# A change to a kernel

A Trainium2 kernel in raw Bass. Each change is traced through the code before it is run; then its result is given, and at the end why.

## The inputs

From the reference program:

~~~python
D_MODEL = 1024
BATCH = 1
SEQ = 256
DEPTH = 1
CHUNK = 64
N_META = 16
HEAD_DIM = 64
Q_BLOCK = 128
POOL_WINDOWS = (2, 4, 8, 16)
N_POOL_GROUPS = 4
POOL_WIDTH = D_MODEL // 4
POOL_GROUP = POOL_WIDTH // N_POOL_GROUPS
FOX_HEADS = (3 * D_MODEL // 8) // HEAD_DIM
FOX_WIDTH = FOX_HEADS * HEAD_DIM
SB_HEADS = (3 * D_MODEL // 8) // HEAD_DIM
SB_WIDTH = SB_HEADS * HEAD_DIM
MIX_WIDTH = POOL_WIDTH + FOX_WIDTH + SB_WIDTH
IN_WIDTH = POOL_WIDTH + 3 * FOX_WIDTH + FOX_HEADS + 3 * SB_WIDTH
IN_SPLITS = (
    POOL_WIDTH,
    POOL_WIDTH + FOX_WIDTH,
    POOL_WIDTH + 2 * FOX_WIDTH,
    POOL_WIDTH + 3 * FOX_WIDTH,
    POOL_WIDTH + 3 * FOX_WIDTH + FOX_HEADS,
    POOL_WIDTH + 3 * FOX_WIDTH + FOX_HEADS + SB_WIDTH,
    POOL_WIDTH + 3 * FOX_WIDTH + FOX_HEADS + 2 * SB_WIDTH,
)
D_FF = ((8 * D_MODEL // 3 + 255) // 256) * 256
EPS = 1e-6
DEPTH_2 = 2
D_FF_2 = 4 * D_MODEL
CONV_CH = D_MODEL // 2
CONV_WIDTH = 31
ATTN_HEAD_DIM = 64
MOBA_BLOCK = 256
def setup_inputs(seed=0):
    out = dict(first_inputs(seed))
    for name, value in second_inputs(seed + 1).items():
        if name != "x":
            out[name + "_2"] = value
    return out
def setup_inputs(seed=0):
    import zlib
    import numpy as np
    out = dict(_drawn_inputs(seed))
    spreads = {}
    factors = {'mix_norm_2': 2.914,
     'ab_ln_g_2': 13.902,
     'ab_ln_b_2': 29.233,
     'c_conv_b_2': 22.279,
     'c_b_r_2': 64.0,
     'c_b_i_2': 28.981,
     'mlp_norm_2': 5.035}
    for name, (base, spread) in spreads.items():
        noise = np.random.default_rng([zlib.crc32(name.encode()), seed]).standard_normal(out[name].shape)
        drawn = base * np.exp(spread * noise) if base else spread * noise
        out[name] = __import__('jax').numpy.asarray(drawn.astype(out[name].dtype))
    for name, factor in factors.items():
        out[name] = (out[name] * factor).astype(out[name].dtype)
    return out
~~~

## The kernel

This version passes the check below. Parts that the changes do not touch are left out, as marked.

~~~python
from contextlib import ExitStack
import concourse.bass as bass
from concourse import mybir
F32 = mybir.dt.float32
F32R = mybir.dt.float32r
ALU = mybir.AluOpType
ACT = mybir.ActivationFunctionType
AX = mybir.AxisListType.X
P = 128
DM = 1024
KC = DM // P
SEQ = 256
NMETA = 16
T1 = NMETA + SEQ
EPS = 1e-6
BIG = 1.0e30
FOX_HEADS = SB_HEADS = 6
HD = 64
QSCALE = HD ** -0.5
POOL_W = 256
FOX_W = FOX_HEADS * HD
# ... lines 22 to 29 stand in the diff
FF2 = 4096 // P
R = 4
LOOKAHEAD = R - 1
# ... lines 33 to 38 left out
MLP2 = IN2 + 20 + KC
IN3 = MLP2 + 2 * FF2
# ... lines 41 to 43 left out
EARLY = tuple(n + i for n in (IN1, MLP1, IN2, MLP2, IN3, MLP3) for i in range(2))
QF, KF, VF, PU, QS, KS, VS = 0, 3, 6, 9, 11, 14, 17
FOX_READY = 10
OUT1_STEP = {0: 0, 1: 1, 2: 2, 3: 3}
# ... lines 48 to 64 stand in the diff
E_MLP2 = E_IN2 + 20
E_IN3 = E_MLP2 + FF2
E_MLP3 = E_IN3 + 16
(ACC_OUT1, ACC_MLP1, ACC_OUT2, ACC_MLP2, ACC_OUT3, ACC_MLP3) = range(6)
(A_NORM1, A_MIX1, A_NORM2, A_MIX0, A_CAT2, A_MLP0, A_MIXC, A_LRU, A_MLPC) = range(9)
(F_MIX1, F_CAT2, F_CONV, F_LRU) = range(4)
(N_NORM1, N_NORM2, N_MIX0, N_MLP0, N_MIXC, N_MLPC, N_FINAL) = range(7)
RS0 = (0, 1, 2, 4, 5, 6, 7)
# ... lines 73 to 79 stand in the diff
GAIN = {N_NORM1: COL["norm1"], N_NORM2: COL["norm2"], N_MIX0: G_PROD, N_MLP0: COL["mlp_norm_2"],
        N_MIXC: COL["mix_norm_2"] + KC, N_MLPC: COL["mlp_norm_2"] + KC, N_FINAL: COL["final_norm_2"]}
SBQ = (0, 112, 240)
SBC = (0, 256, 400)
SBN = (256, 144, 16)
SBW = 416
FOX_U = 2 * FOX_HEADS
MOBA_U = 2 * MOBA_HEADS
FOX_N = (NMETA + P, NMETA + SEQ)
# ... lines 89 to 95 stand in the diff
        def sem(name):
            return ctx.enter_context(nc.semaphore(name))
        bank = [ctx.enter_context(nc.psum_tensor(f"bank{i}", [P, 512], F32)) for i in range(8)]
        gemm_bank = bank[0:2]
        acc_bank = bank[2:6]
        stat_bank = bank[6]
        aux_bank = bank[7]
# ... lines 103 to 108 left out
        af = sb("af", [P, KC, SEQ])
        ahi = sb("ahi", [P, KC, T1], F32R)
        alo = sb("alo", [P, KC, T1], F32R)
        sq = sb("sq", [P, KC, T1])
        gg = sb("gg", [P, KC])
        gmat = sb("gmat", [P, KC, P])
        std = sb("std", [P, T1])
        rstd = sb("rstd", [P, T1])
        r1 = sb("r1", [P, SEQ])
        proj = sb("proj", [P, 20, T1])
# ... lines 119 to 121 left out
        hidlo = sb("hidlo", [P, 2, SEQ], F32R)
        par = sb("par", [P, PAR_N + KC])
        fbias = sb("fbias", [FOX_HEADS, 1])
        poolw = sb("poolw", [P, 2, HD])
        ident = sb("ident", [P, P])
        ones = sb("ones", [P, P])
        block64 = sb("block64", [P, P])
        tri = sb("tri", [P, P])
# ... lines 130 to 147 stand in the diff
        rinv = sb("rinv", [P, 16])
        prob = sb("prob", [P, 3, T1])
        hidg = ssb[:, :, 0:SEQ]
# ... lines 151 to 165 stand in the diff
        gemm_evac, acc_ready, prod_ready = sem("gemm_evac"), sem("acc_ready"), sem("prod_ready")
        x_loaded = [sem(f"x_loaded{i}") for i in range(KC // 2)]
        par_loaded, small_loaded = sem("par_loaded"), sem("small_loaded")
        consts, gprod = sem("consts"), sem("gprod")
        h_ready, h_final = sem("h_ready"), sem("h_final")
        sq_ready, sum_ready, stat_ready, rstd_ready = sem("sq_ready"), sem("sum_ready"), sem("stat_ready"), sem("rstd_ready")
        var2_ready = sem("var2_ready")
        af_ready, ahi_ready, alo_ready = sem("af_ready"), sem("ahi_ready"), sem("alo_ready")
        act_hid, hid_hi, hid_lo = sem("act_hid"), sem("hid_hi"), sem("hid_lo")
        fl_x, fl_ln, cum_ready, cum_t = sem("fl_x"), sem("fl_ln"), sem("cum_ready"), sem("cum_t")
        vT, v_ready = sem("vT"), sem("v_ready")
        s_ready, s_biased, m_ready, p_ready = sem("s_ready"), sem("s_biased"), sem("m_ready"), sem("p_ready")
        p_normed, pT, pT_copied, o_ready = sem("p_normed"), sem("pT"), sem("pT_copied"), sem("o_ready")
        o_copied = sem("o_copied")
        z_ready, z_ln, l_ready, r_ready = sem("z_ready"), sem("z_ln"), sem("l_ready"), sem("r_ready")
# ... lines 181 to 187 stand in the diff
        lam_ln, lam_ready, tap0 = sem("lam_ln"), sem("lam_ready"), sem("tap0")
        lru_sum, lru_gate, lru_exp, lru_aa, lru_m2 = sem("lru_sum"), sem("lru_gate"), sem("lru_exp"), sem("lru_aa"), sem("lru_m2")
        lru_root, lru_gelu, lru_ix, pad0 = sem("lru_root"), sem("lru_gelu"), sem("lru_ix"), sem("pad0")
        dve_chain, act_chain, pool_chain = sem("dve_chain"), sem("act_chain"), sem("pool_chain")
        scaled, fin_ready, fin_pool, stored = sem("scaled"), sem("fin_ready"), sem("fin_pool"), sem("stored")
        gatew = vtok[:, :, :].rearrange("p a b -> p (a b)")[:, 0:2 * DM].rearrange("p (g c t) -> p g c t", g=2, c=KC)
        flat = proj[:, :, :].rearrange("p c t -> p (c t)")
        sb_v_bank = (gemm_bank[0], acc_bank[0], acc_bank[1])
        hsum = (gemm_bank[1], stat_bank)
        consts_done = 16
        def half(b, j):
            return b[:, SEQ * (j % 2):SEQ * (j % 2) + SEQ]
        block = ctx.enter_context(nc.Block())
        @block.sync
        def _(sp):
            for c in range(0, KC, 2):
                sp.dma_start(h[:, c:c + 2, :], xT[:, c:c + 2, :]).then_inc(x_loaded[c // 2], 16)
            for s in range(R):
                sp.dma_start(raw[:, s, :, :], slabs[s]).then_inc(raw_loaded[s], 16)
            with sp.Fori(1, NSLABS // R) as it:
                for s in range(R):
                    sp.wait_ge(lo_done, it * R + (s + 1 - R))
                    sp.dma_start(raw[:, s, :, :], slabs[it * R + s]).then_inc(raw_loaded[s], 16)
            for n in range(NSLABS // R * R, NSLABS):
                sp.wait_ge(lo_done, n + 1 - R)
                sp.dma_start(raw[:, n % R, :, :], slabs[n]).then_inc(raw_loaded[n % R], 16)
# ... lines 214 to 220 left out
        def _(pool):
            n = [0]
            def step(ins):
                n[0] += 1
                ins.then_inc(pool_chain, 1)
                pool.wait_ge(pool_chain, n[0])
# ... lines 227 to 229 left out
            def pair_sums(i, lo=NMETA):
                for j in range(KC // 2):
                    pool.wait_ge(sq_ready, KC * i + 2 * j + 2)
                    a, b = sq[:, 2 * j, lo:], sq[:, 2 * j + 1, lo:]
                    pool.tensor_tensor(t8[:, j, :] if i == N_MIX0 else a, a, b, ALU.add).then_inc(sum_ready, 1)
            pool.memset(ones[:, :], 1.0).then_inc(consts, 1)
# ... lines 236 to 249 left out
            select(fmask[:, :, :], ALU.is_ge, -BIG, NMETA, [[P, 2], [-1, T1]], 1)
            step(pool.memset(sbneg[:, :], 0.0))
            step(pool.memset(sbm[:, :], -1.0))
            for i in range(3):
                for buf, fill in ((sbneg, -BIG), (sbm, 0.0)):
                    select(buf[:, SBC[i]:SBC[i] + SBN[i]], ALU.is_gt, fill, NMETA + SBQ[i] - P * i,
                           [[1, SBN[i]]], -1)
# ... lines 257 to 262 stand in the diff
            step(pool.tensor_tensor(win[:, :, 1:], u_[:, :, 1:], u_[:, :, 0:T1 - 1], ALU.add))
            step(pool.tensor_tensor(win2[:, :, 3:], win[:, :, 3:], win[:, :, 1:T1 - 2], ALU.add))
# ... lines 265 to 289 stand in the diff
            pair_sums(N_MLP0)
            pair_sums(N_MIXC)
            for j in range(KC):
                pool.wait_ge(lru_gate, 2 * j + 2)
                pool.tensor_tensor(y[:, j, :], y[:, j, :], af[:, j, :], ALU.mult).then_inc(lru_ix, 1)
            for j in range(KC):
                pool.wait_ge(lru_exp, j + 1)
                pool.tensor_tensor(sq[:, j, NMETA:], proj[:, 8 + j, NMETA:], proj[:, 8 + j, NMETA:], ALU.mult).then_inc(lru_aa, 1)
            pair_sums(N_MLPC)
            pool.wait_ge(rstd_ready, RS0[N_FINAL] + 1)
            for k in range(FINAL_D, KC):
                pool.wait_ge(scaled, k + 1 - FINAL_D)
                pool.tensor_tensor(y[:, k, :], af[:, k, :], rstd[:, NMETA:], ALU.mult).then_inc(fin_pool, 1)
        @block.scalar
        def _(act):
# ... lines 305 to 309 left out
            act.dma_start(par[:, 0:PAR_N], par_in).then_inc(par_loaded, 16)
            act.dma_start(fbias[:, :], fbias_in).then_inc(small_loaded, 16)
            act.dma_start(poolw[:, :, :], poolw_in).then_inc(small_loaded, 16)
# ... lines 313 to 317 left out
            def split_ahead(n, q=0):
                if n not in EARLY and n + LOOKAHEAD < NSLABS:
                    split(n + LOOKAHEAD, q)
# ... lines 321 to 323 left out
            def residual_hi(i, lo=NMETA):
                for k in range(KC):
# ... lines 326 to 329 left out
                    if i < N_FINAL:
                        g = GAIN[i] + k
                        act.activation(ahi[:, k, lo:], h[:, k, lo:], ACT.Copy, scale=par[:, g:g + 1]).then_inc(ahi_ready, 1)
                    else:
                        act.activation(sq[:, k, lo:], h[:, k, lo:], ACT.Square).then_inc(sq_ready, 1)
            def squares(lo=NMETA):
                for k in range(0, KC, 2):
                    act.activation(sq[:, k:k + 2, lo:], h[:, k:k + 2, lo:], ACT.Square).then_inc(sq_ready, 2)
            def exp_ln_tables():
                act.add_instruction(mybir.InstLoadActFuncSet(name=nc.get_next_instruction_name(), act_func_set_id=6))
            def inverse_root(dst, tmp, src, n, least=eps):
                link(act.activation(tmp, src, ACT.Ln, bias=least[:, 0:1], scale=1.0 / n))
                return act.activation(dst, tmp, ACT.Exp, scale=-0.5)
# ... lines 343 to 350 stand in the diff
                act.activation(dst, src[0:m, 0:dst.shape[1]], ACT.Copy).then_inc(v_ready, 1)
            def head_factors(k, sums):
                first, last = sq[:, k:k + 2, NMETA:], sq[:, k + 2, NMETA:]
                inverse_root(first, first, sums[0][:, :].rearrange("p (a b) -> p a b", a=2), HD).then_inc(hstd, 1)
                inverse_root(last, last, sums[1][:, 0:SEQ], HD).then_inc(hstd, 1)
            def softmax_step(u, units, u0, keys, tiles, t_banks):
                if 2 <= u <= units + 1:
                    v = u - 2
                    act.wait_ge(pT, u0 + v + 1)
                    if v >= 2:
                        act.wait_ge(o_ready, u0 + v - 1)
                    full = P * sum(m == P for m in tiles[v % 2])
                    src = t_banks[v % len(t_banks)]
                    ins = act.activation(probT[:, v % 2, 0:full], src[:, 0:full], ACT.Copy)
                    if tiles[v % 2][-1] < P:
                        m = tiles[v % 2][-1]
                        ins = act.activation(probT[0:m, v % 2, full:full + P], src[0:m, full:full + P], ACT.Copy)
                    ins.then_inc(pT_copied, 1)
                if u < units:
                    act.wait_ge(m_ready, u0 + u + 1)
                    if u >= 3:
                        act.wait_ge(pT, u0 + u - 2)
                    n = keys[u % 2]
                    act.activation(prob[:, u % 3, 0:n], ssb[:, u % 2, 0:n], ACT.Exp, bias=nmax[:, u:u + 1],
                                   accum_out=rsum[:, u:u + 1]).then_inc(p_ready, 1)
# ... lines 376 to 407 left out
            for u in range(FOX_U + 3):
# ... lines 409 to 411 left out
                if u >= 6 and u % 4 == 2:
                    pair = u // 4 - 1
# ... lines 414 to 424 left out
            for i in range(SB_HEADS + 2):
# ... lines 426 to 431 left out
                if i >= 3 and i % 2:
                    pair = (i - 3) // 2
# ... lines 434 to 453 left out
            def swiglu(f, n, q=0):
                split_ahead(n, 3 * q)
                act.wait_ge(gemm_evac, E_MLP1 + 2 * f + 1 + 8 * q)
                act.activation(hid[:, f % 2, :], hidg[:, f % 2, :], ACT.Silu).then_inc(act_hid, 1)
                act.wait_ge(prod_ready, f + 1 + 4 * q)
                act.activation(hidhi[:, f % 2, :], hid2[:, f % 2, :], ACT.Copy).then_inc(hid_hi, 1)
# ... lines 460 to 470 left out
            squares()
            split_early(IN2)
            act.wait_ge(var2_ready, 1)
# ... lines 474 to 498 stand in the diff
                if u in IN2_STEP or u in OUT2_STEP:
                    split_ahead(n)
                    n += 1
                softmax_step(u, MOBA_U, FOX_U, MOBA_N, MOBA_TILES, [stat_bank])
                if u % 4 == 0 and u < MOBA_U:
                    pair = u // 4
                    act.wait_ge(vT, 7 + pair)
                    act.activation(vtok[:, 0:2, P * pair:P * pair + P],
                                   acc_bank[2][:, 0:2 * P].rearrange("p (g d) -> p g d", g=2), ACT.Copy).then_inc(v_ready, 1)
                if u >= 6 and u % 4 == 2:
                    pair = u // 4 - 1
                    act.wait_ge(o_ready, FOX_U + 4 * pair + 4)
# ... lines 511 to 534 stand in the diff
            act.activation(lam[:, 2, :], lam[:, 1, :], ACT.Ln, bias=1.0).then_inc(lam_ln, 1)
            residual_hi(N_MLP0)
            squares()
            split_early(MLP2)
            norm_factor(N_MLP0, stat_bank[:, 0:SEQ])
# ... lines 540 to 573 left out
            for i in range(2 * KC):
                if IN3 + i < OUT3 - 1:
                    split_ahead(IN3 + i)
                if i < KC:
                    w, b = COL["c_conv_w_2"] + KC * (LRU_T - 1) + i, COL["c_conv_b_2"] + i
                    act.wait_ge(gemm_evac, E_IN3 + i + 1)
                    act.activation(af[:, i, :], proj[:, 8 + i, NMETA:], ACT.Identity, scale=par[:, w:w + 1],
                                   bias=par[:, b:b + 1]).then_inc(tap0, 1)
# ... lines 582 to 610 left out
            for k in range(FINAL_D, KC):
                g = GAIN[N_FINAL] + k
                act.activation(af[:, k, :], h[:, k, NMETA:], ACT.Copy, scale=par[:, g:g + 1]).then_inc(scaled, 1)
            norm_factor(N_FINAL, stat_bank[:, 0:SEQ])
        @block.vector
        def _(dve):
# ... lines 617 to 625 left out
            def split_ahead(n, q=0):
                if n not in EARLY and n + LOOKAHEAD < NSLABS:
                    split(n + LOOKAHEAD, q)
# ... lines 629 to 636 stand in the diff
                g = GAIN[i] + k
                dve.wait_ge(ahi_ready, KC * s + k + 1)
                dve.scalar_tensor_tensor(alo[:, k, lo:], h[:, k, lo:], par[:, g:g + 1], ahi[:, k, lo:].bitcast(F32),
                                         ALU.mult, ALU.subtract).then_inc(alo_ready, 1)
# ... lines 641 to 651 left out
            def take(n, src, d, scale=1.0, lo=NMETA, ahead=True):
                dve.wait_ge(slab_used, n + 1)
                dve.scalar_tensor_tensor(proj[:, d, lo:], src[:, lo:T1], scale, rstd[:, lo:],
                                         ALU.mult, ALU.mult).then_inc(gemm_evac, 1)
                if ahead:
                    split_ahead(n)
            def softmax_step(u, units, u0, keys, biased, between=lambda: None):
                if u < units:
                    n = keys[u % 2]
                    dve.wait_ge(s_ready, u0 + u + 1)
                    if u >= 2:
                        dve.wait_ge(p_ready, u0 + u - 1)
                    biased(u, ssb[:, u % 2, 0:n]).then_inc(s_biased, 1)
                    dve.wait_ge(s_biased, u0 + u + 1)
                    dve.tensor_reduce(nmax[:, u:u + 1], ssb[:, u % 2, 0:n], AX, ALU.max, negate=True)\
                       .then_inc(m_ready, 1)
                    between()
                    dve.wait_ge(p_ready, u0 + u + 1)
                    link(dve.reciprocal(rinv[:, u:u + 1], rsum[:, u:u + 1]))
                    dve.tensor_scalar(prob[:, u % 3, 0:n], prob[:, u % 3, 0:n], rinv[:, u:u + 1], None, ALU.mult)\
                       .then_inc(p_normed, 1)
# ... lines 673 to 706 left out
            for u in range(FOX_U + 1):
# ... lines 708 to 712 left out
                if u == 6:
                    dve.wait_ge(pool_d, 1)
                    for w, buf, p0, c in ((2, win, 0, 0), (4, win2, HD, 0), (8, win, 0, 1), (16, win2, HD, 1)):
                        ins = dve.scalar_tensor_tensor(pd[p0:p0 + HD, c, :], buf[p0:p0 + HD, c, NMETA:], 1.0 / w,
# ... lines 717 to 759 left out
            def swiglu(f, n, q=0):
                dve.wait_ge(slab_used, n + 1 + 12 * q)
                src = aux_bank if f == 1 else gemm_bank[0]
                dve.tensor_tensor(hidg[:, f % 2, :], src[:, NMETA:T1], rstd[:, NMETA:], ALU.mult).then_inc(gemm_evac, 1)
                split_ahead(n, 3 * q)
                dve.wait_ge(slab_used, n + 2 + 12 * q)
                dve.tensor_tensor(hidu[:, f % 2, :], gemm_bank[1][:, NMETA:T1], rstd[:, NMETA:], ALU.mult).then_inc(gemm_evac, 1)
                dve.wait_ge(gemm_evac, E_MLP1 + 2 * f + 2 + 8 * q)
                dve.wait_ge(act_hid, f + 1 + 4 * q)
                dve.tensor_tensor(hid2[:, f % 2, :], hidu[:, f % 2, :], hid[:, f % 2, :], ALU.mult).then_inc(prod_ready, 1)
# ... lines 770 to 782 left out
            split_early(IN2)
            dve.wait_ge(stat_ready, N_MIX0 + 1)
# ... lines 785 to 804 stand in the diff
                g = COL["final_norm"] + k
                dve.scalar_tensor_tensor(h[:, k, NMETA:], h[:, k, NMETA:], par[:, g:g + 1], r1[:, :],
                                         ALU.mult, ALU.mult).then_inc(h_final, 1)
            for i, c in enumerate(IN2_FIRST):
                take(IN2 + i, col_bank(i), c, QSCALE if 8 <= c < 12 else 1.0)
# ... lines 810 to 817 stand in the diff
                return dve.scalar_tensor_tensor(dst, dist[:, u % 2, 0:n], -slope, gemm_bank[u % 2][:, 0:n],
# ... lines 819 to 825 stand in the diff
                    n += 1
                if u in OUT2_STEP:
# ... lines 828 to 849 stand in the diff
            def squared_relu(f, n, e0, m0, q=0):
                dve.wait_ge(slab_used, n + 1 + 4 * q)
                dve.scalar_tensor_tensor(hid[:, f % 2, :], col_bank(f)[:, NMETA:T1], 0.0, rstd[:, NMETA:],
                                         ALU.max, ALU.mult).then_inc(gemm_evac, 1)
                split_ahead(n, q)
                dve.wait_ge(gemm_evac, e0 + f + 1 + 2 * q)
                dve.tensor_tensor(hid2[:, f % 2, :], hid[:, f % 2, :], hid[:, f % 2, :], ALU.mult).then_inc(prod_ready, 1)
# ... lines 857 to 891 left out
            for i, c in enumerate(IN3_ORDER):
                take(IN3 + i, col_bank(i), c, ahead=IN3 + i < OUT3 - 1)
                if 1 <= i <= KC:
                    k = i - 1
                    dve.wait_ge(tap0, k + 1)
                    for t in range(LRU_T - 1):
                        w = COL["c_conv_w_2"] + KC * t + k
                        x0 = NMETA - LRU_T + 1 + t
                        ins = dve.scalar_tensor_tensor(af[:, k, :], proj[:, 8 + k, x0:x0 + SEQ], par[:, w:w + 1],
# ... lines 901 to 935 left out
        def _(pe):
# ... lines 937 to 948 left out
            def first_columns(n, s, lo=NMETA):
                slab_ready(n + 1)
                for k in range(KC):
                    pe.wait_ge(ahi_ready, KC * s + k + 1)
                    for b in range(2):
                        dst, slot = gemm_bank[b][:, lo:T1], (n + b) % R
                        for w in (whi, wlo):
                            pe.matmul(dst, w[:, slot, k, :], ahi[:, k, lo:], start=(k == 0 and w is whi), stop=False,
                                      skip_group_check=True)
                for b in range(2):
                    dst, slot = gemm_bank[b][:, lo:T1], (n + b) % R
                    for k in range(KC):
                        if b == 0:
                            pe.wait_ge(alo_ready, KC * s + k + 1)
                        ins = pe.matmul(dst, whi[:, slot, k, :], alo[:, k, lo:], start=False, stop=(k == KC - 1),
                                        skip_group_check=True)
                    ins.then_inc(slab_used, 1)
            def row(n, xh, xl, q=0, first=False, last=False):
                slab_ready(n, q)
                for j in range(KC):
                    ins = three(half(acc_bank[j // 2], j), n, j, xh, xl, start=first and j % 2 == 0, stop=last)
# ... lines 970 to 978 stand in the diff
            def stats(i, lo=NMETA):
                dst = half(stat_bank, 0) if lo else stat_bank[:, 0:T1]
                if i == N_MIX0:
                    pe.wait_ge(gprod, 1 + KC)
                    for k in range(KC):
                        pe.wait_ge(sq_ready, KC * i + k + 1)
                        pe.matmul(half(stat_bank, 1), gmat[:, k, :], sq[:, k, lo:], start=(k == 0), stop=(k == KC - 1))
# ... lines 986 to 991 left out
                for j in range(KC // 2):
                    pe.wait_ge(sum_ready, KC // 2 * i + j + 1)
                    src = t8[:, j, :] if i == N_MIX0 else sq[:, 2 * j, lo:]
                    ins = pe.matmul(dst, ones[:, :], src, start=(j == 0), stop=(j == KC // 2 - 1))
                ins.then_inc(stat_ready, 1)
            def values(g, m, chunks, t0, dst):
                for j, c in enumerate(chunks):
                    ins = pe.transpose(dst[0:m, P * j:P * j + P], proj[:, c, t0:t0 + m], ident[:, :])
                ins.then_inc(vT, 1)
            def softmax_step(u, units, u0, qc, kc, k0, keys, tiles, s_banks, t_banks, o_banks, extra, pair_free):
                if u < units:
                    hd, t = u // 2, u % 2
                    b = HD * (hd % 2)
                    if u >= 2:
                        pe.wait_ge(s_biased, u0 + u - 1)
                    n = keys[t]
                    dst = s_banks[t][:, 0:n]
                    ins = pe.matmul(dst, proj[b:b + HD, qc + hd // 2, NMETA + P * t:NMETA + P * t + P],
                                    proj[b:b + HD, kc + hd // 2, k0:k0 + n], start=True, stop=not extra)
                    if extra:
                        ins = extra(hd, t, dst, n)
                    ins.then_inc(s_ready, 1)
                if 2 <= u <= units + 1:
                    v = u - 2
                    pe.wait_ge(p_normed, u0 + v + 1)
                    if v >= len(t_banks):
                        pe.wait_ge(pT_copied, u0 + v + 1 - len(t_banks))
                    for j, m in enumerate(tiles[v % 2]):
                        ins = pe.transpose(t_banks[v % len(t_banks)][0:m, P * j:P * j + P],
                                           prob[:, v % 3, P * j:P * j + m], ident[:, :])
                    ins.then_inc(pT, 1)
                if u >= 3:
                    v = u - 3
                    hd, t, pair = v // 2, v % 2, v // 4
                    b = HD * (hd % 2)
                    pe.wait_ge(pT_copied, u0 + v + 1)
                    if v % 4 == 0:
                        pair_free(pair)
                    for j, m in enumerate(tiles[t]):
                        ins = pe.matmul(o_banks[pair % len(o_banks)][b:b + HD, P * t:P * t + P],
                                        vtok[0:m, j, HD * hd:HD * hd + HD], probT[0:m, t, P * j:P * j + P],
                                        start=(j == 0), stop=(j == len(tiles[t]) - 1))
                    ins.then_inc(o_ready, 1)
# ... lines 1035 to 1058 left out
            def sb_scores(i):
# ... lines 1060 to 1062 left out
                for j in range(3):
                    k0 = T1 * (KS + ch) + P * j
                    ins = pe.matmul(zb[i % 2][:, SBC[j]:SBC[j] + SBN[j]], flat[b:b + HD, k0:k0 + P],
                                    proj[b:b + HD, QS + ch, NMETA + SBQ[j]:T1], start=(j == 0), stop=False,
                                    skip_group_check=True)
# ... lines 1068 to 1108 left out
            def sb_values(i):
# ... lines 1110 to 1113 left out
                for j in range(3):
                    m = P if j < 2 else NMETA
                    ins = pe.matmul(gemm_bank[0][b:b + HD, SBQ[j]:SEQ], vtok[0:m, j, FOX_W + HD * i:FOX_W + HD * i + HD],
                                    sbp[0:m, SBC[j]:SBC[j] + SBN[j]], start=(j == 0), stop=(j == 2),
                                    skip_group_check=True)
# ... lines 1119 to 1155 left out
                column(IN2 + i, col_bank(i))
            n, taken = IN2 + len(IN2_FIRST), E_IN2 + len(IN2_FIRST)
            def moba_bank(pair):
# ... lines 1159 to 1164 stand in the diff
                    pe.wait_ge(gemm_evac, taken - (1 if u else 0))
                softmax_step(u, MOBA_U, FOX_U, 8, 12, NMETA, MOBA_N, MOBA_TILES, gemm_bank, [stat_bank], [aux_bank],
                             None, moba_bank)
                if new_pair:
                    pe.wait_ge(gemm_evac, taken)
                    for g in range(2):
                        ins = pe.transpose(acc_bank[2][:, P * g:P * g + P],
                                           proj[:, 16 + u // 4, NMETA + P * g:NMETA + P * g + P], ident[:, :])
                    ins.then_inc(vT, 1)
                if u in IN2_STEP:
                    pe.wait_ge(gemm_evac, taken - 1)
# ... lines 1176 to 1198 stand in the diff
                column(base + 2, col_bank(2))
                hidden_row(0, base + 3, m0, first=True)
                hidden_row(1, base + 4, m0 + 1)
                def column_and_row(f, n, q=0):
                    pe.wait_ge(gemm_evac, q * 2 + (e0 + f - 1))
                    column(n, gemm_bank[f % 2], q)
# ... lines 1205 to 1213 left out
            for i in range(2, 2 * KC):
# ... lines 1215 to 1218 left out
                if k < KC:
                    if k == 0:
                        pe.wait_ge(gatew_loaded, 32)
                    pe.wait_ge(af_ready, KC * F_CONV + k + 1)
# ... lines 1223 to 1232 left out
def lay_out(a, np):
# ... lines 1234 to 1262 left out
        mlp[i].append(downs[-1])
    s += mlp[0]
    s += columns(a["c_w_in_2"][0], IN3_ORDER)
# ... lines 1266 to 1271 stand in the diff
        "par": np.ascontiguousarray(np.concatenate([a[name].reshape(-1, P) for name, _ in PAR]).T),
# ... lines 1273 to 1278 stand in the diff
    import concourse.bacc as bacc
    from concourse.bass_utils import run_bass_kernel_spmd as run
    nc = bacc.Bacc("TRN2", target_bir_lowering=False, num_devices=1)
    arrays = {f"in_{k}": v for k, v in lay_out({k: np.asarray(v) for k, v in inputs.items()}, np).items()}
    args = [nc.dram_tensor(k, v.shape, mybir.dt.from_np(v.dtype), kind="ExternalInput").ap() for k, v in arrays.items()]
    out = nc.dram_tensor("out", (P, KC, SEQ), F32, kind="ExternalOutput").ap()
    build(nc, *args, out)
    r = run(nc, [arrays], core_ids=[0])
    return np.ascontiguousarray(r.results[0]["out"].transpose(2, 1, 0)).reshape(1, SEQ, DM)
~~~

## The check

Each version is built for the chip and then run in the instruction-level simulator with its race detector on. The run must end, and the outputs must be finite and agree with the reference within bounds. A version can fail by a data race, a semaphore race, a deadlock, NaN or inf, wrong values, a read of memory that it has not written, or a refusal by the build. The simulator fills memory that was never written with NaN and refuses most reads of bytes that still belong to an earlier tile. The race detector takes semaphore waits and drains, with what follows from them, as order. Queue order serves between TensorE's matmuls and transposes, except in the row-tile case below; on another engine it does not order a compute instruction's write after an earlier compute instruction's read, whatever the distance. It also counts as data races, when nothing orders them, two engines on one PSUM bank and 32-partition quadrant, reads included; two matmuls from different row tiles of one tiling mode into one bank and quadrant; and two Pool instructions in which different Q7 cores both read or both write the same 16 partitions, the cores being counted from each operand's start partition. A wait on an engine's compute instruction covers its earlier compute instructions. Most reads of SBUF or PSUM bytes last written under another tensor's name are refused, padding included.

## Change 1, to the kernel above

~~~diff
--- before.py
+++ after.py
@@ -22,8 +22,9 @@
 MOBA_HEADS = 8
 CONV_T = 31
 CONV_C = 4
-CONV_STEP = 3
-CONV_D = 2
+SHIFTS = 4
+CONV_Q = 8
+CONV_X = SEQ + SHIFTS * (CONV_Q - 1)
 LRU_T = 4
 LRU_C = 8.0
 FF1 = 2816 // P
@@ -48,17 +49,13 @@
 IN2_FIRST = (0, 4, 2, 6, 1, 5, 3, 7, 8, 12, 16)
 GLU_ORDER = (0, 2, 1, 3)
 IN2_STEP = {1: 9, 2: 13, 3: 17, 4: 10, 6: 14, 7: 18, 8: 11, 10: 15, 11: 19}
-OUT2_STEP = {13: 0, 15: 1}
-CAT2_STEP = {12: 0, 14: 1, 16: 2, 18: 3}
 OUT2 = IN2 + 20
-OUT2_ORDER = (4, 5, 6, 7, 0, 1, 2, 3)
+CAT2_ORDER = (0, 1, 2, 4, 5, 6, 7, 3)
+CAT2_STEP = {12: 0, 13: 1, 15: 2, 16: 3, 17: 4}
+OUT2_STEP = {13: 0, 14: 1, 16: 2, 17: 3, 18: 4}
+OUT2_ORDER = tuple(4 + c if c < 4 else c - 4 for c in CAT2_ORDER)
+LN_MEAN_STEP, LN_VAR_STEP = 9, 10
 IN3_ORDER = tuple(range(8, 16)) + tuple(range(8))
-def taps(k0, k1, ahead):
-    return [(t, k0) for t in range(ahead)] + \
-           [x for t in range(CONV_T - ahead) for x in ((t, k1), (t + ahead, k0))] + \
-           [(t, k1) for t in range(CONV_T - ahead, CONV_T)]
-CONV_AHEAD = 6
-DVE_TAPS, ACT_TAPS = taps(0, 1, CONV_AHEAD), taps(2, 3, CONV_AHEAD)
 E_IN1 = 0
 E_MLP1 = E_IN1 + 21
 E_IN2 = E_MLP1 + 2 * FF1
@@ -73,7 +70,7 @@
 PAR = (("norm1", KC), ("norm2", KC), ("final_norm", KC), ("mix_norm_2", 2 * KC), ("mlp_norm_2", 2 * KC),
        ("final_norm_2", KC), ("c_conv_b_2", KC), ("c_b_r_2", KC), ("c_b_i_2", KC), ("c_lambda_2", KC),
        ("pool_scale", 2), ("fox_out_gain", 3), ("sb_out_gain", 3), ("ab_ln_g_2", CONV_C), ("ab_ln_b_2", CONV_C),
-       ("ab_conv_w_2", CONV_T * CONV_C), ("c_conv_w_2", LRU_T * KC))
+       ("c_conv_w_2", LRU_T * KC))
 COL = {name: sum(n for _, n in PAR[:i]) for i, (name, _) in enumerate(PAR)}
 PAR_N = sum(n for _, n in PAR)
 G_PROD = PAR_N
@@ -89,7 +86,7 @@
 FOX_TILES = ((P, NMETA), (P, P, NMETA))
 MOBA_N = (P, 2 * P)
 MOBA_TILES = ((P,), (P, P))
-def build(nc, slabs, xT, par_in, fbias_in, poolw_in, gatew_in, out):
+def build(nc, slabs, xT, par_in, fbias_in, poolw_in, gatew_in, convw_in, out):
     with ExitStack() as ctx:
         def sb(name, shape, dt=F32):
             return ctx.enter_context(nc.sbuf_tensor(name, shape, dt))
@@ -130,18 +127,10 @@
         eps = sb("eps", [P, 1])
         eps2 = sb("eps2", [P, 1])
         zero6 = sb("zero6", [FOX_HEADS, T1])
-        nsel = sb("nsel", [FOX_HEADS, FOX_HEADS, P])
-        fmask = sb("fmask", [P, 2, T1])
-        sbneg = sb("sbneg", [P, SBW])
-        sbm = sb("sbm", [P, SBW])
         dist = sb("dist", [P, 2, SEQ])
-        lf = sb("lf", [FOX_HEADS, 5, T1])
         cum = sb("cum", [FOX_HEADS, T1])
         cumT = sb("cumT", [P, 2 * FOX_HEADS])
         vtok = sb("vtok", [P, 3, 2 * FOX_W])
-        win = sb("win", [P, 2, T1])
-        win2 = sb("win2", [P, 2, T1])
-        pd = sb("pd", [P, 2, SEQ])
         ssb = sb("ssb", [P, 2, T1])
         nmax = sb("nmax", [P, 16])
         rsum = sb("rsum", [P, 16])
@@ -151,15 +140,29 @@
         hidu = prob[:, 0:2, 0:SEQ]
         probT = sb("probT", [P, 2, 3 * P])
         y = sb("y", [P, KC, SEQ])
-        sba = sb("sba", [P, 3, SBW])
-        sbs = sb("sbs", [P, SBW])
-        sbl = sb("sbl", [P, SBW])
-        sbr = sb("sbr", [P, SBW])
-        sbp = sb("sbp", [P, SBW])
-        zpad = sb("zpad", [P, CONV_C, CONV_T - 1 + SEQ])
+        zpad = sb("zpad", [P, CONV_C, CONV_X + SHIFTS])
         t8 = sb("t8", [P, KC, SEQ])
         cv = t8[:, 0:CONV_C, :]
-        cpr = t8[:, CONV_C:KC, :]
+        n_convw, n_zsh = CONV_C * 4 * CONV_Q * 32, CONV_C * 4 * CONV_X
+        shared = sb("shared", [P, n_convw + n_zsh])
+        convw = shared[:, 0:n_convw].rearrange("p (k g q m) -> p k g q m", k=CONV_C, g=4, q=CONV_Q)
+        zsh = shared[:, n_convw:n_convw + n_zsh].rearrange("p (k g x) -> p k g x", k=CONV_C, g=4)
+        place = [0]
+        def first_only(parts, *dims):
+            n = 1
+            for d in dims:
+                n *= d
+            v = shared[0:parts, place[0]:place[0] + n]
+            place[0] += n
+            return v if len(dims) == 1 else v.rearrange("p (a b) -> p a b", a=dims[0])
+        nsel = first_only(FOX_HEADS, FOX_HEADS, P)
+        fmask = first_only(P, 2, T1)
+        sbneg, sbm = first_only(P, SBW), first_only(P, SBW)
+        lf = first_only(FOX_HEADS, 5, T1)
+        win, win2 = first_only(P, 2, T1), first_only(P, 2, T1)
+        pd = first_only(P, 2, SEQ)
+        sba = first_only(P, 3, SBW)
+        sbs, sbl, sbr, sbp = first_only(P, SBW), first_only(P, SBW), first_only(P, SBW), first_only(P, SBW)
         lam = sb("lam", [P, 4, KC])
         raw_loaded = [sem(f"raw_loaded{s}") for s in range(R)]
         hi_done, lo_done, slab_used = sem("hi_done"), sem("lo_done"), sem("slab_used")
@@ -181,7 +184,9 @@
         r_masked, w_ready, sbo_ready, sbo_copied = sem("r_masked"), sem("w_ready"), sem("sbo_ready"), sem("sbo_copied")
         pool_d, pool_mixed = sem("pool_d"), sem("pool_mixed")
         hsq, hstat, hstd = sem("hsq"), sem("hstat"), sem("hstd")
-        glu, z_pad, conv, cprod, cused = sem("glu"), sem("z_pad"), sem("conv"), sem("cprod"), sem("cused")
+        glu, z_pad, convw_loaded = sem("glu"), sem("z_pad"), sem("convw_loaded")
+        z_shifted = [sem(f"z_shifted{i}") for i in range(CONV_C)]
+        conv_summed, conv = sem("conv_summed"), sem("conv")
         ln_mean, ln_dev, ln_sq, ln_var = sem("ln_mean"), sem("ln_dev"), sem("ln_sq"), sem("ln_var")
         ln_std, ln_norm = sem("ln_std"), sem("ln_norm")
         gatew_loaded = sem("gatew_loaded")
@@ -257,6 +262,7 @@
             step(pool.iota(dist[:, :, :], pattern=[[P, 2], [-1, SEQ]], base=0, channel_multiplier=1,
                            allow_small_or_imprecise_dtypes=True))
             select(dist[:, :, :], ALU.is_ge, BIG, 0, [[P, 2], [-1, SEQ]], 1)
+            step(pool.memset(zpad[:, :, CONV_T - 1 + SEQ:], 0.0))
             pool.memset(zpad[:, :, 0:CONV_T - 1], 0.0).then_inc(consts, 1)
             pool.wait_ge(gemm_evac, E_IN1 + 1 + PU + 2)
             u_ = proj[:, PU:PU + 2, :]
@@ -265,25 +271,19 @@
             step(pool.tensor_tensor(win[:, 1, 7:], win2[:, 1, 7:], win2[:, 1, 3:T1 - 4], ALU.add))
             pool.tensor_tensor(win2[:, 1, 15:], win[:, 1, 15:], win[:, 1, 7:T1 - 8], ALU.add).then_inc(pool_d, 1)
             pair_sums(N_NORM2)
+            for k in range(CONV_C):
+                pool.dma_start(convw[:, k, :, :, :], convw_in[:, k, :, :, :]).then_inc(convw_loaded, 16)
             pair_sums(N_MIX0)
-            def gated(i):
+            for i in range(CONV_C):
                 k = GLU_ORDER[i]
                 pool.wait_ge(glu, i + 1)
-                pool.tensor_tensor(zpad[:, k, CONV_T - 1:], proj[:, k, NMETA:], sq[:, k, NMETA:], ALU.mult).then_inc(z_pad, 1)
-            gated(0)
-            gated(1)
-            for i, (t, k) in enumerate(ACT_TAPS):
-                if i == 2:
-                    gated(2)
-                if i == CONV_AHEAD:
-                    gated(3)
-                if t == 0:
-                    pool.sem_inc(cused, 1)
-                    continue
-                pool.wait_ge(cprod, i + 1)
-                last = max(x for x in range(i) if ACT_TAPS[x][1] == k)
-                pool.wait_ge(cused, last + 1)
-                pool.tensor_tensor(cv[:, k, :], cv[:, k, :], cpr[:, i % 4, :], ALU.add).then_inc(cused, 1)
+                pool.tensor_tensor(zpad[:, k, CONV_T - 1:CONV_T - 1 + SEQ], proj[:, k, NMETA:], sq[:, k, NMETA:], ALU.mult)\
+                    .then_inc(z_pad, 1)
+                pool.wait_ge(z_pad, i + 1)
+                for s in range(SHIFTS):
+                    for g in range(4):
+                        pool.dma_start(zsh[32 * s:32 * s + 32, k, g, :], zpad[32 * g:32 * g + 32, k, s:s + CONV_X])\
+                            .then_inc(z_shifted[i], 16)
             pool.wait_ge(o_ready, FOX_U + MOBA_U)
             for g in range(2):
                 pool.dma_start(gatew[:, g, :, :], gatew_in[g]).then_inc(gatew_loaded, 16)
@@ -343,8 +343,9 @@
             def norm_factor(i, src, lo=NMETA):
                 act.wait_ge(stat_ready, i + 1)
                 inverse_root(rstd[:, lo:], std[:, lo:], src, DM).then_inc(rstd_ready, 1)
-            def operand_hi(s, f, k):
-                act.wait_ge(af_ready, KC * f + k + 1)
+            def operand_hi(s, f, i, k=None):
+                k = i if k is None else k
+                act.wait_ge(af_ready, KC * f + i + 1)
                 act.activation(ahi[:, k, NMETA:], af[:, k, :], ACT.Copy).then_inc(ahi_ready, 1)
             def values(g, m, dst, src):
                 act.wait_ge(vT, g + 1)
@@ -474,25 +475,12 @@
             inverse_root(rstd[:, NMETA:], std[:, NMETA:], std[:, NMETA:], DM, eps2).then_inc(rstd_ready, 1)
             act.wait_ge(rstd_ready, RS0[N_MIX0] + 1)
             inverse_root(r1[:, :], std[:, NMETA:], half(stat_bank, 0), DM).then_inc(rstd_ready, 1)
-            done = [0]
-            def conv_products(count):
-                for i in range(done[0], min(done[0] + count, len(ACT_TAPS))):
-                    t, k = ACT_TAPS[i]
-                    act.wait_ge(z_pad, GLU_ORDER.index(k) + 1)
-                    if i >= 4:
-                        act.wait_ge(cused, i - 3)
-                    dst = cv[:, k, :] if t == 0 else cpr[:, i % 4, :]
-                    w = COL["ab_conv_w_2"] + CONV_C * t + k
-                    act.activation(dst, zpad[:, k, t:t + SEQ], ACT.Copy, scale=par[:, w:w + 1]).then_inc(cprod, 1)
-                done[0] += count
             for i in range(len(IN2_FIRST)):
                 split_ahead(IN2 + i)
                 if i in (1, 3, 5, 7):
                     k = GLU_ORDER[i // 2]
                     act.wait_ge(gemm_evac, E_IN2 + i + 1)
                     act.activation(sq[:, k, NMETA:], proj[:, 4 + k, NMETA:], ACT.Sigmoid).then_inc(glu, 1)
-                if i >= 5:
-                    conv_products(2 if i < 8 else 3)
             exp_ln_tables()
             n = IN2 + len(IN2_FIRST)
             for u in range(MOBA_U + 3):
@@ -511,24 +499,28 @@
                     act.activation(af[:, pair, :], aux_bank[:, 0:SEQ], ACT.Copy).then_inc(af_ready, 1)
                 if u == max(IN2_STEP) + 1:
                     act.wait_ge(slab_used, OUT2)
-                if u in CAT2_STEP:
-                    operand_hi(A_CAT2, F_CAT2, CAT2_STEP[u])
-                conv_products(CONV_STEP if u < MOBA_U - 1 else len(ACT_TAPS))
-                if u == MOBA_U:
+                if 2 <= u <= 2 * CONV_C and u % 2 == 0:
+                    i = u // 2 - 1
+                    act.wait_ge(conv_summed, i + 1)
+                    act.activation(cv[:, GLU_ORDER[i], :], half(acc_bank[3], i), ACT.Copy).then_inc(conv, 1)
+                if u == LN_MEAN_STEP:
                     for k in range(CONV_C):
                         act.wait_ge(ln_dev, k + 1)
                         act.activation(sq[:, k, NMETA:], cv[:, k, :], ACT.Square).then_inc(ln_sq, 1)
-            split_ahead(OUT2 + 2)
-            act.wait_ge(ln_var, 1)
-            inverse_root(r1[:, :], std[:, NMETA:], gemm_bank[1][:, 0:SEQ], CONV_C * P).then_inc(ln_std, 1)
-            split_ahead(OUT2 + 3)
-            for k in range(CONV_C):
-                g, b = COL["ab_ln_g_2"] + k, COL["ab_ln_b_2"] + k
-                act.wait_ge(ln_norm, k + 1)
-                act.activation(af[:, 4 + k, :], cv[:, k, :], ACT.Silu, scale=par[:, g:g + 1], bias=par[:, b:b + 1]).then_inc(af_ready, 1)
-                operand_hi(A_CAT2, F_CAT2, 4 + k)
-            for n in range(OUT2 + 4, MLP2):
-                split_ahead(n)
+                if u == LN_VAR_STEP:
+                    act.wait_ge(ln_var, 1)
+                    inverse_root(r1[:, :], std[:, NMETA:], half(acc_bank[3], 1), CONV_C * P).then_inc(ln_std, 1)
+                if u == MOBA_U:
+                    for k in range(CONV_C):
+                        g, b = COL["ab_ln_g_2"] + k, COL["ab_ln_b_2"] + k
+                        act.wait_ge(ln_norm, k + 1)
+                        act.activation(af[:, 4 + k, :], cv[:, k, :], ACT.Silu, scale=par[:, g:g + 1], bias=par[:, b:b + 1])\
+                            .then_inc(af_ready, 1)
+                if u in CAT2_STEP:
+                    operand_hi(A_CAT2, F_CAT2, CAT2_STEP[u], CAT2_ORDER[CAT2_STEP[u]])
+            for i in range(max(CAT2_STEP.values()) + 1, KC):
+                operand_hi(A_CAT2, F_CAT2, i, CAT2_ORDER[i])
+                split_ahead(OUT2 + i)
             exp_ln_tables()
             link(act.activation(lam[:, 0, :], par[:, COL["c_lambda_2"]:COL["c_lambda_2"] + KC], ACT.Abs))
             link(act.activation(lam[:, 1, :], lam[:, 0, :], ACT.Exp, scale=-1.0))
@@ -629,8 +621,9 @@
             def split_early(n):
                 split(n + LOOKAHEAD)
                 split(n + 1 + LOOKAHEAD)
-            def operand_lo(s, k):
-                dve.wait_ge(ahi_ready, KC * s + k + 1)
+            def operand_lo(s, i, k=None):
+                k = i if k is None else k
+                dve.wait_ge(ahi_ready, KC * s + i + 1)
                 dve.tensor_tensor(alo[:, k, NMETA:], af[:, k, :], ahi[:, k, NMETA:].bitcast(F32), ALU.subtract)\
                    .then_inc(alo_ready, 1)
             def residual_lo(i, s, k, lo=NMETA):
@@ -785,20 +778,6 @@
             link(dve.tensor_scalar(std[:, NMETA:], half(stat_bank, 0), EPS, None, ALU.mult))
             dve.tensor_tensor(std[:, NMETA:], half(stat_bank, 1), std[:, NMETA:], ALU.add).then_inc(var2_ready, 1)
             dve.wait_ge(rstd_ready, RS0[N_MIX0] + 1)
-            at = [0]
-            def conv_taps(count):
-                for i in range(at[0], min(at[0] + count, len(DVE_TAPS))):
-                    t, k = DVE_TAPS[i]
-                    c = COL["ab_conv_w_2"] + CONV_C * t + k
-                    w, src = par[:, c:c + 1], zpad[:, k, t:t + SEQ]
-                    if t == 0:
-                        dve.wait_ge(z_pad, GLU_ORDER.index(k) + 1)
-                        ins = dve.tensor_scalar(cv[:, k, :], src, w, None, ALU.mult)
-                    else:
-                        dve.wait_ge(conv, max(x for x in range(i) if DVE_TAPS[x][1] == k) + 1)
-                        ins = dve.scalar_tensor_tensor(cv[:, k, :], src, w, cv[:, k, :], ALU.mult, ALU.add)
-                    ins.then_inc(conv, 1)
-                at[0] += count
             def final_residual(k):
                 if k == 0:
                     dve.wait_ge(rstd_ready, RS0[N_MIX0] + 2)
@@ -810,8 +789,6 @@
                 if i < 4:
                     final_residual(2 * i)
                     final_residual(2 * i + 1)
-                else:
-                    conv_taps(3)
             def alibi_bias(u, dst):
                 n = MOBA_N[u % 2]
                 slope = 2.0 ** (-8.0 * (u // 2 + 1) / MOBA_HEADS)
@@ -819,7 +796,7 @@
                                                 ALU.mult, ALU.add)
             n = IN2 + len(IN2_FIRST)
             for u in range(MOBA_U + 3):
-                softmax_step(u, MOBA_U, FOX_U, MOBA_N, alibi_bias, lambda: conv_taps(1))
+                softmax_step(u, MOBA_U, FOX_U, MOBA_N, alibi_bias)
                 if u in IN2_STEP:
                     c = IN2_STEP[u]
                     take(n, acc_bank[n % 2], c, QSCALE if 8 <= c < 12 else 1.0)
@@ -828,22 +805,19 @@
                     split_ahead(n)
                     n += 1
                 if u in CAT2_STEP:
-                    operand_lo(A_CAT2, CAT2_STEP[u])
-                conv_taps(2 if u < MOBA_U - 1 else len(DVE_TAPS))
-                if u == MOBA_U:
+                    operand_lo(A_CAT2, CAT2_STEP[u], CAT2_ORDER[CAT2_STEP[u]])
+                if u == LN_MEAN_STEP:
                     dve.wait_ge(ln_mean, 1)
                     for k in range(CONV_C):
-                        dve.scalar_tensor_tensor(cv[:, k, :], gemm_bank[0][:, 0:SEQ], -1.0 / (CONV_C * P), cv[:, k, :],
+                        dve.scalar_tensor_tensor(cv[:, k, :], half(acc_bank[3], 0), -1.0 / (CONV_C * P), cv[:, k, :],
                                                  ALU.mult, ALU.add).then_inc(ln_dev, 1)
-            split_ahead(OUT2 + 2)
-            dve.wait_ge(ln_std, 1)
-            for k in range(CONV_C):
-                dve.tensor_tensor(cv[:, k, :], cv[:, k, :], r1[:, :], ALU.mult).then_inc(ln_norm, 1)
-            split_ahead(OUT2 + 3)
-            for k in range(CONV_C):
-                operand_lo(A_CAT2, 4 + k)
-            for n in range(OUT2 + 4, MLP2):
-                split_ahead(n)
+                if u == LN_VAR_STEP + 1:
+                    dve.wait_ge(ln_std, 1)
+                    for k in range(CONV_C):
+                        dve.tensor_tensor(cv[:, k, :], cv[:, k, :], r1[:, :], ALU.mult).then_inc(ln_norm, 1)
+            for i in range(max(CAT2_STEP.values()) + 1, KC):
+                operand_lo(A_CAT2, i, CAT2_ORDER[i])
+                split_ahead(OUT2 + i)
             acc_add(ACC_OUT2, MLP2 - 1, N_MLP0, A_MLP0)
             split_early(MLP2)
             dve.wait_ge(rstd_ready, RS0[N_MLP0] + 1)
@@ -970,9 +944,10 @@
                     if last and j % 2 and j < KC - 1:
                         ins.then_inc(acc_ready, 1)
                 ins.then_inc(slab_used, 1)
-            def operand_row(n0, s, i):
+            def operand_row(n0, s, i, k=None):
+                k = i if k is None else k
                 pe.wait_ge(alo_ready, KC * s + i + 1)
-                row(n0 + i, ahi[:, i, NMETA:], alo[:, i, NMETA:], first=(i == 0), last=(i == KC - 1))
+                row(n0 + i, ahi[:, k, NMETA:], alo[:, k, NMETA:], first=(i == 0), last=(i == KC - 1))
             def hidden_row(f, n, m, q=0, first=False, last=False):
                 pe.wait_ge(hid_lo, m + 1)
                 row(n, hidhi[:, f % 2, :], hidlo[:, f % 2, :], q, first, last)
@@ -1159,6 +1134,20 @@
                 pe.wait_ge(v_ready, 7 + pair)
                 if pair >= 1:
                     pe.wait_ge(af_ready, KC * F_CAT2 + pair)
+            def conv_half(i, part):
+                k = GLU_ORDER[i]
+                if part == 0:
+                    pe.wait_ge(convw_loaded, 16 * CONV_C)
+                    pe.wait_ge(z_shifted[i], 16 * 4 * SHIFTS)
+                    if i >= 1:
+                        pe.wait_ge(conv, i)
+                for q in range(part * CONV_Q // 2, (part + 1) * CONV_Q // 2):
+                    for g in range(4):
+                        ins = pe.matmul(half(acc_bank[3], i)[32 * g:32 * g + 32, :], convw[:, k, g, q, :],
+                                        zsh[:, k, g, SHIFTS * q:SHIFTS * q + SEQ], start=(q == 0), stop=(q == CONV_Q - 1),
+                                        skip_group_check=True)
+                if part == 1:
+                    ins.then_inc(conv_summed, 1)
             for u in range(MOBA_U + 3):
                 new_pair = u % 4 == 0 and u < MOBA_U
                 if new_pair:
@@ -1176,23 +1165,23 @@
                     column(n, acc_bank[n % 2])
                     n, taken = n + 1, taken + 1
                 if u in OUT2_STEP:
-                    operand_row(OUT2, A_CAT2, OUT2_STEP[u])
+                    operand_row(OUT2, A_CAT2, OUT2_STEP[u], CAT2_ORDER[OUT2_STEP[u]])
                     n += 1
-                if u == MOBA_U:
-                    pe.wait_ge(conv, len(DVE_TAPS))
-                    pe.wait_ge(cused, len(ACT_TAPS))
-                    pe.wait_ge(s_biased, FOX_U + MOBA_U)
+                if 1 <= u <= 2 * CONV_C:
+                    conv_half((u - 1) // 2, (u - 1) % 2)
+                if u == LN_MEAN_STEP:
+                    pe.wait_ge(conv, CONV_C)
                     for k in range(CONV_C):
-                        ins = pe.matmul(gemm_bank[0][:, 0:SEQ], ones[:, :], cv[:, k, :], start=(k == 0),
+                        ins = pe.matmul(half(acc_bank[3], 0), ones[:, :], cv[:, k, :], start=(k == 0), stop=(k == CONV_C - 1))
+                    ins.then_inc(ln_mean, 1)
+                if u == LN_VAR_STEP:
+                    pe.wait_ge(ln_sq, CONV_C)
+                    for k in range(CONV_C):
+                        ins = pe.matmul(half(acc_bank[3], 1), ones[:, :], sq[:, k, NMETA:], start=(k == 0),
                                         stop=(k == CONV_C - 1))
-                    ins.then_inc(ln_mean, 1)
-            operand_row(OUT2, A_CAT2, 2)
-            for k in range(CONV_C):
-                pe.wait_ge(ln_sq, k + 1)
-                ins = pe.matmul(gemm_bank[1][:, 0:SEQ], ones[:, :], sq[:, k, NMETA:], start=(k == 0), stop=(k == CONV_C - 1))
-            ins.then_inc(ln_var, 1)
-            for i in range(3, KC):
-                operand_row(OUT2, A_CAT2, i)
+                    ins.then_inc(ln_var, 1)
+            for i in range(max(OUT2_STEP.values()) + 1, KC):
+                operand_row(OUT2, A_CAT2, i, CAT2_ORDER[i])
             def squared_relu_mlp(base, e0, m0, s, i):
                 first_columns(base, s)
                 stats(i)
@@ -1266,6 +1255,10 @@
     s += rows(a["c_w_out_2"][0])
     s += mlp[1]
     x = np.concatenate([a["meta_tokens"], a["x"][0]])
+    convw = np.zeros((SHIFTS, 32, CONV_C, 4, CONV_Q, 32), np.float32)
+    for t in range(CONV_T):
+        for c in range(32):
+            convw[t % SHIFTS, c, :, :, t // SHIFTS, c] = a["ab_conv_w_2"][0, t].reshape(CONV_C, 4, 32)[:, :, c]
     return {
         "slabs": np.stack(s).reshape(NSLABS, P, KC, P),
         "xT": np.ascontiguousarray(x.T.reshape(KC, P, T1).transpose(1, 0, 2)),
@@ -1273,6 +1266,7 @@
         "fbias": np.ascontiguousarray(a["forget_bias"].T),
         "poolw": np.ascontiguousarray(a["pool_w"][0].reshape(2, 2 * HD, HD).transpose(1, 0, 2)),
         "gatew": np.stack([a["c_w_r_2"][0].transpose(1, 0, 2), a["c_w_i_2"][0].transpose(1, 0, 2)]),
+        "convw": convw.reshape(P, CONV_C, 4, CONV_Q, 32),
     }
 def kernel(**inputs):
     import numpy as np
~~~

### Trace

1. Diff, in order.
   - Constants: SHIFTS=4, CONV_Q=8, CONV_X=284; new CAT2_ORDER, CAT2_STEP, OUT2_STEP and OUT2_ORDER; LN steps 9 and 10; the tap lists go.
   - PAR loses 124 columns; `convw_in` is added.
   - `shared` holds convw and zsh, and also first-block buffers nsel through sbp; zpad becomes 288 wide; cpr goes.
   - Semaphores: convw_loaded, z_shifted[4] and conv_summed are new; cprod and cused go; conv moves to ACT.
   - Pool: a zpad tail memset, 4 convw DMAs, 64 shift DMAs.
   - ACT: copies of the conv result to cv, LN squares and root inside the loop, reordered operands. DVE: centring and scaling inside the loop.
   - PE: conv_half and both LN sums in acc_bank[3]; operand rows take a channel k.
   - Host: convw layout.

2. Sizes. convw is 4·4·8·32=4096 words and zsh is 4·4·284=4544, so `shared` is 8640 words, 34560 B. First-block views: 768+544+416+416+1360+544+544+512+1248+4·416=8016 words, which fits. The old separate buffers took 32064 B, so growth is 2496+32−496=2032 B. Printed buffers, plus the inferable h, raw, whi, wlo and hid set, total: weights 49152, h/af/ahi/alo/sq 43008, gg and gmat 4128, std/rstd/r1 3200, proj 21760, hid set 8192, par 608, poolw 512, four squares 2048, zero6/dist/cum 4224, vtok 9216, ssb/prob/probT 8512, y/t8 16384, zpad 4608, shared 34560, small ones about 500. The sum is about 210.6 kB. The Trainium skill's SBUF page leaves about 208 KiB (212992 B) on trn2. It fits, narrowly; the h, weight and hid sizes are inferred from their uses.

3. Can the convw DMAs overwrite live first-block bytes? They follow `pair_sums(N_NORM2)`, which waits for all eight sq_ready of norm 2. Those squares follow the first out-projection, whose last rows PE issues after its fox and sb matmuls, and the residual add. PE's nsel, pd and sbp reads and DVE's fmask and win reads therefore precede. Pool's last win read increments pool_d, which DVE waits on at u=6. Some of the middle links are left out. zsh is written later still, after glu. All views lie in one tensor, so no name changes.

4. zpad. Data fills columns 30..285, and the new memset fills 286 and 287 under `step`. The largest DMA read ends at 3+284=287, inside 288. The head memset has no `step`, but the DMA follows `pool.wait_ge(z_pad, i + 1)` on a later Pool instruction, which covers it. Each k has its own row, so later multiplies do not touch bytes being read.

5. DMA counts. Each i issues 4·4 DMAs on its own semaphore, 256 in total; PE waits `16 * 4 * SHIFTS`=256. convw_loaded reaches 64 and PE waits 64. Only full totals are waited on, so no partial count can satisfy a wait. The destinations cover partitions 0..127 for every g. Each SBUF side steps partitions only in dim 0.

6. Arithmetic. Host: `convw[t % 4, c, :, :, t // 4, c]` takes a 4×4 value. On PE, row 32s+c of zsh at 4q+x is zpad[32g+c, k, s+4q+x], tap t=s+4q. t=31 has zero weight and multiplies finite bytes. The last window ends at 28+256=284. build's argument order matches the dict.

7. Written bits. The four g outputs lie in separate quadrants, and the skill's PSUM page puts the clear at bank × quadrant. So `start=(q == 0)` for g=1 leaves g=0's bits. Half 1's start clears half 0's bits only after half 0 is complete. K is 128 throughout, so no row tiles differ.

8. Bank 3 timing. First use is at PE u=1; at u=0 PE waited for gemm_evac=taken, so every earlier column is evacuated. Trip i=0: parts at u=1,2, ACT copies at u=2, PE at u=3 waits conv 1. Trip i=3: parts at u=7,8, copy at u=8, PE at u=9 waits conv 4. The mean goes to half 0; DVE reads it and increments ln_dev; ACT squares after each ln_dev; PE's variance waits ln_sq 4, so DVE's read is over before bank 3 is written. In-loop columns use only acc_bank 0 and 1, the transposes of `proj` bank 2 and those of `prob` stat_bank.

9. Could the u=13 output row meet readers of banks 0..3? It waits alo_ready from DVE u=12. That follows DVE's take at u=11 and its ln_std wait, hence ACT's read of half 1. ACT's u=12 operand_hi comes after its vtok copy from bank 2, and DVE waits on it. Closed for all four.

10. cv, sq, r1, std. ACT writes cv after PE's stats read t8. Squares overwrite sq after Pool's multiply, through z_pad, z_shifted, PE and conv_summed. DVE scales cv after ln_std, which follows the squares and the mean. ACT's rewrite of std and r1 at u=10 follows DVE's wait on the second rstd_ready, carried by ln_dev.

11. af_ready order. Pairs land at u=6,10,14 (af 0,1,2), SiLU at u=16 gives 4..7, pair 3 at u=18. CAT2_ORDER is (0,1,2,4,5,6,7,3), the same. moba_bank for pair 3 waits count 3 at u=15, before any SiLU increment, so it still means pair 2. OUT2_ORDER becomes (4,5,6,0,1,2,3,7), the matching weight rows. ACT's first ahi write at u=12 still follows `slab_used, OUT2`.

12. Deadlock. Operand steps 12,13,15,16,17 feed rows 13,14,16,17,18. ACT's split_ahead(OUT2+1) at u=14 needs row 0 at PE u=13, fed by DVE u=12. At u=18 it needs row 3 at PE u=17, fed by DVE u=16. After the loop, i=6 needs row 5, fed by the preceding operand. There are 5+3=8 calls, as before. LN: PE u=9 → DVE u=9 → ACT u=9 → PE u=10 → ACT u=10 → DVE u=11 → ACT u=16. No cycle.

13. Removed waits. The s_biased wait guarded gemm_bank[0] for the old mean, now in bank 3; the next gemm_bank columns need residual operands made after DVE's last bias. The cused and conv waits guarded tap chains that are gone.

14. Weighing. No fault was found. The riskiest access is the reuse of acc_bank[3], closed by `pe.wait_ge(conv, i)`, `pe.wait_ge(ln_sq, CONV_C)` and alo_ready. The remaining risks are SBUF space and the left-out first-block links. A pass is forecast.

Verdict before the run: it passes the check (chance of passing: 83 in 100).

### Result

The version failed with a data race.

~~~text
RaceCondition: Single-core race (core 0)
WRITE(ahi) without proper synchronization with prior op READ(ahi) which is PE instruction #3390, but this WRITE is only synchronized with PE instructions through #3378.
Prior Instruction I-5618 :  PE Matmult out=[dt.float32@bank5_set+256:[[512, 128], [1, 256]]] in=[dt.float32r@ahi_set+832:[[2176, 128], [1, 256]], dt.float32r@wlo_set+2944:[[4096, 128], [1, 128]]] start_tensor_calc=False stop_tensor_calc=True tile_size=(128, 128) tile_position=(0, 0)  update:S[slab_used]++1
Current Instruction I-1147 : ACT Activation wait:S[h_ready]>=20 out=[dt.float32r@ahi_set+832:[[2176, 128], [1, 256]]] in=[dt.float32@h_set+832:[[2176, 128], [1, 256]], 0, dt.float32@par_set+43:[[152, 128], [1, 1]], 0] func=ActivationFunctionType.Copy  update:S[ahi_ready]++1
~~~

## Trying a fix

The write is ACT's `residual_hi(N_MLP0)` copy for k=3: 832 = 3*272+16, `par_set+43` is `mlp_norm_2` plus 3, and `h_ready>=20` is the fourth residual of the third accumulation. The prior read is PE's final output row: bank5, half 1 is j=7, and its operand is also ahi channel 3. `CAT2_ORDER` put channel 3 last; formerly channel 7 was last. `row` signals `acc_ready` after j=3, which releases h channel 3 while j=4..7, twelve matmuls, still read ahi[3] and alo[3]: 3390-3378 = 12. With channel 3 read last, a repair must order this overwrite after the last row, so after `slab_used` reaches `MLP2`. Waiting at that one channel keeps the new order and the overlap of channels 0 to 2. DVE's alo[3] overwrite has no such slip: it follows DVE's own wait on `slab_used` in `acc_add`.

~~~diff
--- before.py
+++ after.py
@@ -330,4 +330,6 @@
                     if i < N_FINAL:
                         g = GAIN[i] + k
+                        if i == N_MLP0 and k == CAT2_ORDER[-1]:
+                            act.wait_ge(slab_used, MLP2)
                         act.activation(ahi[:, k, lo:], h[:, k, lo:], ACT.Copy, scale=par[:, g:g + 1]).then_inc(ahi_ready, 1)
                     else:
~~~

Slab MLP2-1 is the last output row, so `slab_used` at `MLP2` covers all its reads of ahi[3] and alo[3]. Channels 0 to 2 and 4 to 7 are read only by earlier rows, covered by `acc_ready`. The wait should not deadlock: both operands and every split that the row needs precede it on ACT and DVE. No space or count changes. The remaining risk is a later fault that this race hid, or wrong values. Chance of passing: 87 in 100.

The patched version passed the check.

The run confirms that ordering the channel 3 overwrite after the last output row closes the reported race; the patched version was not run on a chip. It does not test `alo` alone. The wait is real order at the point of conflict. It gives up the last row's overlap with ACT's copies from channel 3 on. Withholding `row`'s early `acc_ready` would also serve, but would hold every channel. The `h_ready` reading partly rests on left-out lines and is likely.

## Why change 1 failed

The rule comes from code and message: the operand of the last row may be rewritten only after j=7, because every j of that row reads it, while `acc_ready` vouches only for the chunks already done. Before the change the last row read channel 7, whose rewrite follows the last residual chunk, so the early release was harmless. A chip has the same unordered access, and the Trainium skill's architecture overview calls that a real hazard; wrong values there are possible, not run.

The trace in hindsight. No step visited the next writer of `ahi`. Step 11 checked `CAT2_ORDER` only against af_ready counts and weight rows, and looked backwards with "ACT's first ahi write at u=12 still follows `slab_used, OUT2`". It never asked when `residual_hi(N_MLP0)` may overwrite each channel.

Step 13 came near with "the next gemm_bank columns need residual operands", but followed only the bank. It was assumed that permuting k between producer and consumer is neutral once counts match.

Step 14 is false where it finds no fault and lists only SBUF space and the first-block links as remaining risks.

The left-out lines carry the h_ready wait and its link to `acc_ready`, but the early release in `row`, the permuted last read in `operand_row` and the 0 to 7 order of `residual_hi` were visible. The patched version passed with one added wait on `slab_used`, so the orders of steps 7 to 9 needed no mending.

To carry over. When a change permutes the order in which operand channels are consumed, find the last matmul that reads each channel and check that the next phase's writer of that channel is ordered after it, especially where a last row signals partial completion.
